# A change to a kernel

A Trainium2 kernel in raw Bass. Each change is traced through the code before it is run; then its result is given, and at the end why.

## The inputs

From the reference program:

~~~python
D_MODEL = 1024
BATCH = 1
SEQ = 512
DEPTH = 1
PLE_DIM = 256
M_HEADS = 4
M_HEAD_DIM = 128
M_WIDTH = M_HEADS * M_HEAD_DIM
M_CONV = 4
M_CHUNK = 64
DA_HEADS = 4
DA_HEAD_DIM = 64
DA_V_DIM = 2 * DA_HEAD_DIM
DA_QK_WIDTH = DA_HEADS * 2 * DA_HEAD_DIM
DA_WIDTH = DA_HEADS * DA_V_DIM
Q_BLOCK = 128
REL_BUCKETS = 32
REL_MAX_DIST = 128
D_FF = 2816
FFN_CONV = 3
N_BRANCHES = 2
EPS = 1e-6
NEG_BIG = -1e30
SPLITS = (M_WIDTH, M_WIDTH, M_WIDTH, M_WIDTH, M_HEADS, M_HEADS,
          DA_QK_WIDTH, DA_QK_WIDTH, DA_WIDTH, N_BRANCHES * D_MODEL)
IN_COLS = sum(SPLITS)
_first_inputs = first_inputs
DEPTH_2 = 2
N_MIXERS = 3
BLOCK = 128
NORM_EPS = 1e-6
SB_HEADS = 16
SB_HEAD_DIM = 64
SB_WIDTH = SB_HEADS * SB_HEAD_DIM
MLA_HEADS = 8
MLA_NOPE_DIM = 128
MLA_ROPE_DIM = 64
MLA_QK_DIM = MLA_NOPE_DIM + MLA_ROPE_DIM
MLA_V_DIM = 128
MLA_Q_RANK = 256
MLA_KV_RANK = 128
MLA_WIDTH = MLA_HEADS * MLA_V_DIM
ROPE_THETA = 10000.0
SWA_HEADS = 16
SWA_KV_HEADS = 4
SWA_HEAD_DIM = 64
H_A = 8
def setup_inputs(seed=0):
    out = dict(first_inputs(seed))
    for name, value in second_inputs(seed + 1).items():
        if name != "x":
            out[name + "_2"] = value
    for name, value in third_inputs(seed + 2).items():
        if name != "x":
            out[name + "_3"] = value
    return out
def setup_inputs(seed=0):
    import zlib
    import numpy as np
    out = dict(_drawn_inputs(seed))
    spreads = {}
    factors = {'m_conv_b': 7.518,
     'norm_ple_g': 8.0,
     'l0_norm_2': 8.0,
     'l1_norm_2': 8.0,
     'l1_q_a_norm_2': 8.0,
     'l1_kv_a_norm_2': 8.0,
     'l1_q_head_norm_2': 8.0,
     'l1_k_head_norm_2': 8.0,
     'norm_post_g_3': 23.424,
     'b_ada_3': 8.0,
     'norm_pre_g_3': 8.0,
     'sgu_ln_g_3': 6.527,
     'sgu_ln_b_3': 6.444,
     'sgu_b_3': 6.519,
     'fox_b_f_3': 3.939,
     'gnorm_a_g_3': 5.737,
     'gnorm_b_g_3': 5.94}
    for name, (base, spread) in spreads.items():
        noise = np.random.default_rng([zlib.crc32(name.encode()), seed]).standard_normal(out[name].shape)
        drawn = base * np.exp(spread * noise) if base else spread * noise
        out[name] = __import__('jax').numpy.asarray(drawn.astype(out[name].dtype))
    for name, factor in factors.items():
        out[name] = (out[name] * factor).astype(out[name].dtype)
    return out
~~~

## The kernel

This version passes the check below. Parts that the changes do not touch are left out, as marked.

~~~python
from contextlib import ExitStack
import numpy as np
import concourse.bass as bass
from concourse import mybir
F32 = mybir.dt.float32
F32R = mybir.dt.float32r
ALU = mybir.AluOpType
ACT = mybir.ActivationFunctionType
AX = mybir.AxisListType
P = 128
S = 512
D = 1024
DT = D // P
NQ = S // P
# ... lines 15 to 24 left out
MLA_HEADS, MLA_ROPE = 8, 64
MLA_QK = 128 + MLA_ROPE
Q_RANK, KV_RANK = 256, 128
FOX_HEADS, FOX_D = 8, 64
# ... lines 29 to 36 left out
PCOLS = dict(
# ... lines 38 to 40 left out
    eps=1, eps2=1, eps_da=1, rel=4)
# ... lines 42 to 61 left out
G_FF = G_FFN2 + 3 * CH
G_U, G_VG, G_FV, G_FQK, G_OUT4 = (G_FF + 1, G_FF + 4), G_FF + 2, G_FF + 5, G_FF + 7, G_FF + 11
FOX_TILES = FOX_HEADS * NQ
# ... lines 65 to 72 left out
G_FFN3 = G_OUT4 + 4
NPANEL = G_FFN3 + 3 * CH
ARENA_N = 17472
def build(nc, x_in, p_in, par_in, con_in, hot_in, rows_in, sguw_in, w_in, ada_in, rel_tmp, out, stage):
    with ExitStack() as ctx:
# ... lines 78 to 80 left out
        def sem(name):
            if name not in sems:
                sems[name] = ctx.enter_context(nc.semaphore(name))
            return sems[name]
# ... lines 85 to 87 left out
        YH = sb("YH", [P, DT, S], F32R)
        YL = sb("YL", [P, DT, S], F32R)
# ... lines 90 to 98 left out
        COLS = sb("COLS", [P, 64])
        SHIFT = sb("SHIFT", [P, 48], F32R)
        ARENA = sb("ARENA", [P, ARENA_N])
        PS = ctx.enter_context(nc.psum_tensor("PS", [P, 8, S], F32))
        PSF = PS[:, :, :].rearrange("p b n -> p (b n)")
        def par(name, i=0, rows=slice(0, P)):
            return PAR[rows, bass.ds(POFF[name] + i, 1)]
        def con(name):
            return CON[:, COFF[name]:COFF[name] + CCOLS[name]]
        IDENT, ONES, CAUSAL, NEGM = (con(n) for n in ("ident", "ones", "causal", "neg"))
# ... lines 109 to 122 left out
            def tiles(self, k, n=S):
                return self(k * n).rearrange("p (k n) -> p k n", k=k)
# ... lines 125 to 166 left out
        RAW = QKT0 = a.tiles(4)
        QKT = [QKT0, a.tiles(4)]
        RK, KBASE = a(S), a(S)
        PB, PT = a.tiles(2), a.tiles(2)
        RQ = PB[:, 0, :]
        a = Carve()
        GSQ = ARENA[:, 0:8 * S].rearrange("p (k n) -> p k n", k=8)
        UG, VGT, FV = a.tiles(4), a.tiles(NQ, 512), a.tiles(NQ, 512)
        LNB, SGW, SGB = a.tiles(2), a(1024).rearrange("p (h i) -> p h i", h=8), a(512).rearrange("p (q i) -> p q i", q=4)
        YA, YB = a.tiles(4), a.tiles(4)
        FQ, FK = a.tiles(2), a.tiles(2)
# ... lines 178 to 183 stand in the diff
            return PS[rows, b, :]
        @block.sync
        def _(sp):
            sp.dma_start(PAR[:, :], par_in).then_inc(sem("par_dma"), 16)
            sp.dma_start(WT[0][:, 0:PANEL // 2], w_in[0][:, 0:PANEL // 2]).then_inc(sem("w_dma0"), 16)
            for q in range(4):
                sp.dma_start(X[:, 2 * q:2 * q + 2, :], x_in[:, 2 * q:2 * q + 2, :]).then_inc(sem(f"x_dma{q}"), 16)
            sp.dma_start(CON[:, :], con_in).then_inc(sem("con_dma"), 16)
            sp.dma_start(WT[1][:, :], w_in[1]).then_inc(sem("w_dma1"), 16)
            def panel(g, s):
                sp.wait_ge(sem("w_lo"), g - 1)
# ... lines 195 to 241 left out
        def _(pe):
            n = dict(sq=0, acc=0, h=0, pending=False)
            tiles = [0]
            def open_panel(g):
                pe.wait_ge(sem("w_lo"), g + 1)
                return g
            def take():
                t = tiles[0]
                tiles[0] += 1
                b = t % 2
                if t >= 2:
                    pe.wait_ge(sem(f"a_free{b}"), t // 2)
                return b
            def exact3(o, w, r, first, last):
                i0 = nc.tensor.matmul(o, w[0], r[0], start=first, stop=False, skip_group_check=True)
                nc.tensor.matmul(o, w[0], r[1], start=False, stop=False, skip_group_check=True)
                i2 = nc.tensor.matmul(o, w[1], r[0], start=False, stop=last, skip_group_check=True)
# ... lines 259 to 265 left out
            def feature_tiles(g, s, kt, ncol, rh, rl, cols, base=0, first_of_panel=True, bank=None, done="a_done"):
# ... lines 267 to 275 left out
            def token_tiles(g, s, kt, ncol, width, nt):
                per = S // width
                for t0 in range(0, NQ, per):
                    for c in range(0, ncol, width):
# ... lines 280 to 288 left out
                        i2.then_inc(sem("a_done"), 1)
            h_hi, h_lo = (lambda k: HH[:, k, :]), (lambda k: HL[:, k, :])
            y_hi, y_lo = (lambda k: YH[:, k, :]), (lambda k: YL[:, k, :])
            def square(k):
                pe.wait_ge(sem("sq_ready"), n["sq"] + k + 1)
                i = nc.tensor.matmul(psb(3), ONES, SQP[:, k, :], start=k == 0, stop=k == DT - 1, skip_group_check=True)
# ... lines 295 to 297 left out
            def post_sum(bank, meanwhile):
# ... lines 299 to 302 left out
                for k in range(POST_ACC, DT):
# ... lines 304 to 306 left out
                    for t in range(NQ):
                        m = nc.tensor.matmul(PS[:, bank + t, 0:1], part[:, P * t:P * (t + 1)], ONES[:, 0:1], start=k == POST_ACC,
                                             stop=k == DT - 1, skip_group_check=True)
# ... lines 310 to 313 left out
            def shift_sums(g, c, m, o, opens=False):
                pe.wait_ge(sem("shift_ready"), 1)
                for k in range(DT):
                    w, v = wtile(g % 2, DT, 256, k, c, c + P) if g != G_FF else wtile(g % 2, DT, P, k, c, c + P), \
                        SHIFT[:, 16 * m + 2 * k:16 * m + 2 * k + 2]
                    i0 = nc.tensor.matmul(PS[:, o, 0:2], w[0], v, start=k == 0, stop=False, skip_group_check=True)
                    nc.tensor.matmul(PS[:, o, 0:2], w[1], v, start=False, stop=k == DT - 1, skip_group_check=True)
# ... lines 321 to 334 left out
            def raw_tile(g, c, b, src=(HH, HL), ncol=256, opens=False, sums=None, last=False, shift=None, warm=0):
# ... lines 336 to 339 left out
                for k in range(DT):
                    h_tile(k)
                    w = wtile(s, DT, ncol, k, c, c + P)
                    i0 = nc.tensor.matmul(psb(b), w[0], src[0][:, k, :], start=k == 0, stop=False, skip_group_check=True)
                    i1 = nc.tensor.matmul(psb(b), w[0], src[1][:, k, :], start=False, stop=False, skip_group_check=True)
                    i2 = nc.tensor.matmul(psb(b), w[1], src[0][:, k, :], start=False, stop=k == DT - 1, skip_group_check=True)
# ... lines 346 to 349 left out
                    if sums == "tiles":
# ... lines 351 to 353 left out
                i2.then_inc(sem("a_done"), 1)
# ... lines 355 to 370 left out
            def out_gemm(g0, src, ready):
                for g in range(g0, g0 + 4):
                    open_panel(g)
                    for c in (0, P):
# ... lines 375 to 381 left out
                        i2.then_inc(sem("a_done"), 1)
# ... lines 383 to 385 left out
            def out_step(g, src, ready, c, b, k):
                pe.wait_ge(sem(ready), k + 1)
                i0, i2 = exact3(psb(b), wtile(g % 2, 8, 256, k, c, c + P), (src[0][:, k, :], src[1][:, k, :]), k == 0, k == DT - 1)
                if c == 0 and k == 0:
                    used(g, i0)
                if k == DT - 1:
                    i2.then_inc(sem("a_done"), 1)
# ... lines 393 to 438 left out
            def vd_tile(q, half):
# ... lines 440 to 450 left out
                i2.then_inc(sem("a_done"), 1)
# ... lines 452 to 477 left out
            def da_panel(v):
# ... lines 479 to 482 left out
                for step in range(DA_STEPS[i], DA_STEPS[i + 1]):
# ... lines 484 to 491 left out
                    if k == DT - 1:
                        i2.then_inc(sem("a_done"), 1)
            def da_score(v):
# ... lines 495 to 499 left out
                for c in range(2):
                    r = slice(64 * c, 64 * c + 64)
                    m = nc.tensor.matmul(PS[:, b + c, 0:w], QB_[r, h % 2, P * j:w], KB_[r, h % 2, 0:w], start=True, stop=False,
                                         skip_group_check=True)
                pe.wait_ge(sem("dbias_ready"), h + 1)
                o = 512 * (h % 2) + 384 - P * j
                for c in range(2):
                    for part in (LBH, LBL):
                        m = nc.tensor.matmul(PS[:, b + c, 0:w], FLIP_R, part[:, o:o + w], start=False, stop=part is LBL,
                                             skip_group_check=True)
# ... lines 510 to 520 left out
            def da_squares(h):
                b = take()
                pe.wait_ge(sem("dsq_ready"), h + 1)
                nc.tensor.matmul(psb(b), ONES, SQB_, start=True, stop=True).then_inc(sem("a_done"), 1)
# ... lines 525 to 559 left out
            def ffn(g0, sums="one", shift=None, raws=2, src=(HH, HL)):
                t0 = tiles[0]
                def up(c, par_g):
                    raw = isinstance(c, int) and c == 0
                    for q in range(4):
# ... lines 565 to 570 left out
                        if not (isinstance(t, int) and t < 2):
                            pe.wait_ge(sem(f"a_free{b}"), (t0 + q) // 2 + 2 * c)
                        if raw and q < raws:
                            raw_tile(g, P * (q % 2), b, src, opens=q % 2 == 0 and (q > 0 or sums != "tiles"), sums=None if q else sums,
                                     last=src[0] is HH and q == raws - 1,
                                     shift=None if shift is None or (sums == "tiles" and not q) else (shift, SHIFT_BANKS[shift][q]),
                                     warm=WARM if sums == "tiles" and not q else 0)
# ... lines 578 to 585 left out
                        i2.then_inc(sem("a_done"), 1)
# ... lines 587 to 628 left out
            for p in range(SB_PAIRS):
                pe.wait_ge(sem("sqk_ready"), 2 * (p + 1))
                for i in (1, 3, 2, 0):
                    if p and i == 0:
                        pe.wait_ge(sem("so_read"), p)
                    for e in range(2):
                        b0, r = 2 + 3 * e, slice(64 * e, 64 * e + 64)
                        z = PSF[:, S * b0 + ZOFF[i]:S * b0 + ZOFF[i] + BLK[i]]
                        nc.tensor.matmul(z, SK_[r, p % 2, P * i:P * (i + 1)], SQ_[r, p % 2, P * i:S], start=i != 3, stop=False,
                                         skip_group_check=True)
# ... lines 639 to 649 left out
                else:
                    open_panel(G_OUT2)
                    ob = take(), take()
# ... lines 653 to 668 left out
                if p < SB_PAIRS - 1:
                    for k in range(5, 8):
                        i0, i2 = exact3(psb(bk), wtile(g % 2, 8, 256, k, P, 2 * P), (h_hi(k), h_lo(k)), False, k == 7)
                    i2.then_inc(sem("a_done"), 1)
                pe.wait_ge(sem("sa_ready"), 2 * p + 2)
                for i in range(NQ):
                    for e in range(2):
                        w = 2 * p + e
                        m = nc.tensor.matmul(PS[64 * e:64 * e + 64, 2, P * i:S], SV[:, i, 64 * w:64 * w + 64],
                                             AZ[e][:, ZOFF[i]:ZOFF[i] + BLK[i]], start=i == 0, stop=i == NQ - 1, skip_group_check=True)
                m.then_inc(sem("so_ready"), 1)
            for e in range(2):
                out_step(G_OUT2, (YH, YL), "sy_ready", P * e, ob[e], DT - 1)
            for g in range(G_OUT2 + 1, G_OUT2 + 4):
                open_panel(g)
# ... lines 684 to 689 left out
            for k0, k1 in ((0, 2), (2, 3)):
# ... lines 691 to 693 left out
                m.then_inc(sem("a_done"), 1)
            for g in range(G_MLG + 1, G_MLG + 4):
                raw_panel(g)
            def mla_v(t0, t1):
                s = G_MLV % 2
                for t in range(t0, t1):
                    for c in range(2):
                        b = take()
                        i0, i2 = exact3(psb(b), (YH[:, LAT + 2, P * t:P * (t + 1)], YL[:, LAT + 2, P * t:P * (t + 1)]),
# ... lines 703 to 705 left out
                        i2.then_inc(sem("a_done"), 1)
            def mla_proj(h, rope):
                g = mlh(h)
                ql = (lambda k: YH[:, LAT + k, :]), (lambda k: YL[:, LAT + k, :])
                kl = (lambda k: YH[:, LAT + 2, :]), (lambda k: YL[:, LAT + 2, :])
                if rope:
                    feature_tiles(g, g % 2, 2, 256, *ql, (P,), first_of_panel=False)
                else:
                    open_panel(g)
                    feature_tiles(g, g % 2, 2, 256, *ql, (0,))
                    feature_tiles(g, g % 2, 1, P, *kl, (0,), base=512, first_of_panel=False)
            def mla_sums(h):
                b = take()
                pe.wait_ge(sem("hc_ready"), h + 1)
                for k in (0, 2):
                    for t in range(NQ):
                        m = nc.tensor.matmul(PS[:, b, 2 * k + t:2 * k + t + 1], SQR[:, k, P * t:P * (t + 1)], ONES[:, 0:1],
                                             start=True, stop=True, skip_group_check=True)
                m.then_inc(sem("a_done"), 1)
            def mla_spread(h):
                b = take()
                pe.wait_ge(sem("hdiag_ready"), h + 1)
                for t in range(NQ):
                    m = nc.tensor.matmul(PS[:, b, P * t:P * (t + 1)], ONES, RK[:, P * t:P * (t + 1)], start=True, stop=True,
                                         skip_group_check=True)
                m.then_inc(sem("a_done"), 1)
            def mla_score(v):
                h, j = divmod(v, NQ)
# ... lines 734 to 738 left out
                if v >= 2:
                    pe.wait_ge(sem("pe_exp"), v - 1)
                nc.tensor.matmul(o, QK[:, 0, q], QK[:, 2, k], start=True, stop=False, skip_group_check=True)
                nc.tensor.matmul(o, QK[:, 1, q], QK[:, 3, k], start=False, stop=False, skip_group_check=True)
                nc.tensor.matmul(o[:, P * j:P * (j + 1)], IDENT_R, NEGM_R, start=False, stop=True, skip_group_check=True)\
                    .then_inc(sem("s_ready"), 1)
            def mla_values(v):
                h, j = divmod(v, NQ)
# ... lines 747 to 749 left out
                for kb in range(j + 1):
                    m = nc.tensor.matmul(PS[:, 6 + h % 2, P * j:P * (j + 1)], LV[:, kb, P * h:P * (h + 1)], PT[:, v % 2, P * kb:P * (kb + 1)],
                                         start=kb == 0, stop=kb == j, skip_group_check=True)
                if j == NQ - 1:
                    m.then_inc(sem("o_ready"), 1)
# ... lines 755 to 757 left out
            open_panel(G_MLV)
# ... lines 759 to 764 left out
            n["att"] = NQ * MLA_HEADS
            ob = {}
            mla_score(0)
            for v in range(n["att"]):
                h, j = divmod(v, NQ)
                if v + 1 < n["att"]:
                    mla_score(v + 1)
                if j == 0 and h + 1 < MLA_HEADS:
                    mla_sums(h + 1)
                if j == 1 and h + 1 < MLA_HEADS:
                    mla_spread(h + 1)
                if j >= 2 and h + 2 < MLA_HEADS:
                    mla_proj(h + 2, j == 3)
                pe.wait_ge(sem("pn_ready"), v + 1)
                if v >= 2:
                    pe.wait_ge(sem("pt_ready"), v - 1)
                for kb in range(j + 1):
                    m = nc.tensor.transpose(PS[:, 4 + v % 2, P * kb:P * (kb + 1)], PB[:, v % 2, P * kb:P * (kb + 1)], IDENT)
# ... lines 783 to 785 left out
            mla_values(n["att"] - 1)
            out_gemm(G_OUT3, (YH, YL), "mly_ready")
            ffn(G_FFN2, shift=0)
            def shift_ahead(g, m):
                open_panel(g)
# ... lines 791 to 793 left out
            raw_tile(G_FF, 0, take(), ncol=P, sums="tiles", warm=WARM)
            g = open_panel(G_U[0])
# ... lines 796 to 806 left out
            for q in range(4):
                b = take()
                for t in range(NQ):
                    for e in range(2):
                        hd = 2 * q + e
                        m = nc.tensor.matmul(PS[64 * e:64 * e + 64, b, P * t:P * (t + 1)], VGT[:, t, 64 * hd:64 * hd + 64], SGW[:, hd, :],
                                             start=True, stop=True, skip_group_check=True)
                m.then_inc(sem("a_done"), 1)
            fq = dict(b=0)
            def fox_panel(v):
# ... lines 817 to 820 left out
                for step in range(FOX_STEPS[i], FOX_STEPS[i + 1]):
                    c, k = divmod(step, DT)
                    if step == 0:
                        open_panel(g)
# ... lines 825 to 829 left out
                    if k == DT - 1:
                        i2.then_inc(sem("a_done"), 1)
            def fox_score(v):
                w, j = divmod(v, NQ)
                p, e = divmod(w, 2)
                r, q, k = slice(64 * e, 64 * e + 64), slice(P * j, P * (j + 1)), slice(0, P * (j + 1))
                o = PS[:, 2 + v % 2, k]
                pe.wait_ge(sem("fqk_ready"), 2 * (p + 1))
                pe.wait_ge(sem("pe_exp"), n["att"] + v - 1)
                nc.tensor.matmul(o, FQ[r, p % 2, q], FK[r, p % 2, k], start=True, stop=False, skip_group_check=True)
                nc.tensor.matmul(o, LBH[:, S + w:S + w + 1].to_broadcast([P, P]), LBH[:, k], start=False, stop=False,
                                 skip_group_check=True)
# ... lines 842 to 856 stand in the diff
                    m = nc.tensor.matmul(psb(b), ONES, GSQ[:, 4 * q + k, :], start=k == 0, stop=k == 3)
                return m
            n["att"] = NQ * MLA_HEADS
            fox_panel(-1)
            pe.wait_ge(sem("ncum_ready"), 1)
            fox_score(0)
            for v in range(FOX_TILES):
                j = v % NQ
                if v + 1 < FOX_TILES:
                    fox_score(v + 1)
# ... lines 867 to 890 stand in the diff
            for g in range(G_OUT4 + 1, G_OUT4 + 4):
                open_panel(g)
                feature_tiles(g, g % 2, 8, 256, y_hi, y_lo, (0, P))
            post_sum(2, lambda: shift_ahead(G_FFN3, 2))
            ffn(G_FFN3, sums="tiles", shift=2)
            def last_add(k, src):
                m = nc.tensor.matmul(psb(LAST_BANKS[k]), IDENT, src[:, k, :], start=src is X, stop=src is not X, skip_group_check=True)
                if src is not X:
                    m.then_inc(sem("last_added"), 1)
            post_sum(0, lambda: (last_add(0, X), last_add(1, X)))
            for k in range(LAST):
# ... lines 902 to 906 left out
        def _(act):
            n = dict(nt=0, ms=0, acc=0, ru=0, rr=0, att=0, x=0)
            tiles = [0]
            def f(o, i, fn, **kw):
                return nc.scalar.activation(o, i, fn, **kw)
# ... lines 912 to 919 left out
            def take():
                t = tiles[0]
                tiles[0] += 1
                act.wait_ge(sem("a_done"), t + 1)
                return t % 2
            def skip(k):
                tiles[0] += k
            def free(i, b):
                i.then_inc(sem(f"a_free{b}"), 1)
# ... lines 929 to 951 left out
            def post_root(bank):
                act.wait_ge(sem("ms_ready"), n["ms"])
                f(COLS[:, 40:44], PS[:, bank:bank + NQ, 0], ACT.Sqrt, scale=1.0 / D, bias=par("eps")).then_inc(sem("root_ready"), 1)
# ... lines 955 to 960 left out
            def sqrt_ahead():
                f(COLS[:, 31:32], par("eps"), ACT.Sqrt)
            def root():
                act.wait_ge(sem("ms_ready"), n["ms"])
                f(NRS, psb(3), ACT.Sqrt, scale=1.0 / D, bias=par("eps")).then_inc(sem("root_ready"), 1)
# ... lines 966 to 970 left out
            def normalise(shift=None, last=None, meanwhile=None):
                for k in range(DT):
                    act.wait_ge(sem("nt_ready"), n["nt"] + k + 1)
                    if last is not None:
                        if k < DT - 1:
                            act.wait_ge(sem("raw_used"), n["ru"] + k + 1)
                        else:
                            act.wait_ge(sem("a_done"), last + 1)
                    if shift is None:
                        i = nc.scalar.copy(HH[:, k, :], NT[:, k % 3, :])
                    else:
                        i = f(HH[:, k, :], NT[:, k % 3, :], ACT.Identity, bias=shift(k))
# ... lines 983 to 988 left out
            def out_gemm(g0, gain):
                for q in range(4):
                    next_panel(g0 + q)
                    skip(2)
# ... lines 993 to 1010 left out
            raw(lambda k: par("norm_mix", k))
# ... lines 1012 to 1014 left out
            skip(1)
# ... lines 1016 to 1027 left out
            f(LROW[4][0:4, :], LROW[4][0:4, :], ACT.Ln, bias=1.0).then_inc(sem("lf_ready"), 1)
# ... lines 1029 to 1042 left out
            skip(2 * M_HEADS)
# ... lines 1044 to 1085 left out
            f(MCOL[:, 3, :], MCOL[:, 3, :], ACT.Sqrt, scale=1.0 / P).then_inc(sem("mrs_ready"), 1)
# ... lines 1087 to 1090 left out
            def qk_copy(g, Q, K, w, name, scale=1.0):
                next_panel(g)
                for dst, sc in ((Q, scale), (K, 1.0)):
                    b = take()
                    f(dst[:, w % 2, :], psb(b), ACT.Copy, scale=sc).then_inc(sem(f"a_free{b}"), 1)
# ... lines 1096 to 1186 left out
            def ffn(g0, conv, shift=None, opened=False):
# ... lines 1188 to 1190 left out
                def mid(c):
                    for q in range(2):
# ... lines 1193 to 1195 left out
                        else:
                            act.wait_ge(sem("a_done"), t0 + 4 * c + q + 1)
# ... lines 1198 to 1258 left out
            def raw_final(k):
                fresh(k)
                f(YH[:, k, :], X[:, k, :], ACT.Copy, scale=COLS[:, 32 + k:33 + k]).then_inc(sem("hh_ready"), 1)
# ... lines 1262 to 1264 left out
                f(SQ2[:, (k - 1) % 2, :] if k else ACC2, X[:, k, :], ACT.Square, scale=par("norm_final", k)).then_inc(sem("sq_ready2"), 1)
            act.wait_ge(sem("gg_ready"), 1)
            for k in range(DT):
# ... lines 1268 to 1272 left out
                f(PSG[:, k % 2, :], psb(b), ACT.Sigmoid).then_inc(sem(f"a_free{b}"), 1)
# ... lines 1274 to 1280 left out
            f(NRS, NRS, ACT.Sqrt, scale=1.0 / D, bias=par("eps2")).then_inc(sem("root_ready"), 1)
            f(FIRST, psb(3), ACT.Sqrt, scale=1.0 / D, bias=par("eps")).then_inc(sem("first_ready"), 1)
# ... lines 1283 to 1295 left out
            for p in range(SB_PAIRS):
# ... lines 1297 to 1303 left out
                for e in range(2):
                    f(AZ[e], AZ[e], ACT.Ln, bias=1.0).then_inc(sem("sln_ready"), 1)
# ... lines 1306 to 1323 left out
            out_gemm(G_OUT2, lambda k: par("l1_norm", k))
# ... lines 1325 to 1342 left out
            free(f(RQ, psb(b), ACT.Sqrt, scale=1.0 / Q_RANK, bias=par("eps")), b)
            b = take()
            free(f(RK, psb(b), ACT.Sqrt, scale=1.0 / KV_RANK, bias=par("eps")), b)
# ... lines 1346 to 1353 left out
            def mla_proj(h, kinds="qkr"):
                for k, g in ((0, "qn_g"), (2, "kn_g")):
# ... lines 1356 to 1359 left out
                    free(f(QKT[h % 2][:, k, :], psb(b), ACT.Copy, scale=par(g)), b)
# ... lines 1361 to 1363 left out
            def mla_root(h):
                b = take()
                free(f(COLS[:, 32 + 8 * (h % 2):40 + 8 * (h % 2)], PS[:, b, 0:8], ACT.Sqrt, scale=1.0 / MLA_QK, bias=par("eps")), b)
                act.drain().then_inc(sem("hroot_ready"), 1)
            def mla_exp(v):
                h, j = divmod(v, NQ)
# ... lines 1370 to 1373 left out
                f(PB[:, v % 2, 0:P * (j + 1)], PS[:, 2 + v % 2, 0:P * (j + 1)], ACT.Exp, scale=COLS[:, c:c + 1],
                  bias=COLS[:, 16 + j:17 + j], accum_out=COLS[:, j:j + 1]).then_inc(sem("pe_exp"), 1)
# ... lines 1376 to 1381 left out
            skip(1)
            next_panel(mlh(1))
            mla_proj(1)
            n["att"] = NQ * MLA_HEADS
            mla_exp(0)
            for v in range(n["att"]):
                h, j = divmod(v, NQ)
                if j == 2 and h + 2 < MLA_HEADS:
                    mla_proj(h + 2, "q")
                if j == 1 and h + 1 < MLA_HEADS:
                    skip(1)
                if v + 1 < n["att"]:
                    mla_exp(v + 1)
                if j == 0 and h + 1 < MLA_HEADS:
                    mla_root(h + 1)
                if j == 2 and h + 2 < MLA_HEADS:
                    mla_proj(h + 2, "k")
                if j == 3 and h + 2 < MLA_HEADS:
# ... lines 1400 to 1402 left out
                if j == 3 and h + 2 < MLA_HEADS:
# ... lines 1404 to 1410 left out
            skip(1)
            next_panel(G_U[0])
            b = take_raw()
            free(f(UG[:, 0, :], psb(b), ACT.Gelu_apprx_tanh, bias=COLS[:, 28:29]), b)
            def u_last():
                b = take_raw()
                free(f(UG[:, 1, :], psb(b), ACT.Gelu_apprx_tanh, bias=COLS[:, 29:30]), b)
                next_panel(G_VG)
            normalise(lambda k: MOD[:, 24 + k:25 + k], last=tiles[0], meanwhile=u_last)
            act.dma_start(LNB, rows_in[:, 0:1024].rearrange("p (k n) -> p k n", k=2)).then_inc(sem("rows_dma"), 16)
# ... lines 1421 to 1425 left out
            f(NCUM[0:8, :], NCUM[0:8, :], ACT.Ln, bias=1.0).then_inc(sem("fl_ready"), 1)
# ... lines 1427 to 1437 left out
            f(STAT[:, 40:44], STAT[:, 40:44], ACT.Sqrt, bias=par("eps")).then_inc(sem("lr_ready"), 1)
            for q in range(2):
                v_panel(G_FV + q, FV, 256 * q)
            qk_copy(G_FQK, FQ, FK, 0, "fqk_ready")
            skip(4)
# ... lines 1443 to 1450 left out
                    free(nc.scalar.copy((FQ if i == 2 else FK)[:, p % 2, :], psb(b)), b)
                if i == 6:
                    act.drain().then_inc(sem("fqk_ready"), 2)
            def fox_exp(v):
                j = v % NQ
                act.wait_ge(sem("nm_ready"), n["att"] + v + 1)
                act.wait_ge(sem("ptr_ready"), n["att"] + v - 1)
                f(PB_[:, v % 2, 0:P * (j + 1)], PS[:, 2 + v % 2, 0:P * (j + 1)], ACT.Exp, scale=FOX_D ** -0.5,
                  bias=COLS[:, 16 + j:17 + j], accum_out=COLS[:, j:j + 1]).then_inc(sem("pe_exp"), 1)
            def gate_square(q, k, src):
                f(GSQ[:, 4 * q + k, :], src[:, k, :], ACT.Square).then_inc(sem("gsq_ready"), 1)
# ... lines 1462 to 1468 stand in the diff
                act.drain().then_inc(sem("groot_ready"), 1)
            n["att"] = NQ * MLA_HEADS
            fox_panel(-1)
            fox_exp(0)
            for v in range(FOX_TILES):
                j = v % NQ
# ... lines 1475 to 1486 stand in the diff
                act.wait_ge(sem("ptr_ready"), n["att"] + v + 1)
                nc.scalar.copy(PT_[:, v % 2, 0:P * (j + 1)], PS[:, 4 + v % 2, 0:P * (j + 1)]).then_inc(sem("pt_ready"), 1)
            act.wait_ge(sem("fo_read"), 4)
            gate_square(1, 3, YB)
            gate_root(1)
            for k in range(4):
                act.wait_ge(sem("gn_ready"), k + 1)
                nc.scalar.copy(YH[:, 4 + k, :], YB[:, k, :]).then_inc(sem("gh_ready"), 1)
            for q in range(4):
                next_panel(G_OUT4 + q)
                skip(2)
# ... lines 1498 to 1511 left out
        def _(dve):
            n = dict(root=0, hh=0, sq=0, att=0)
            tiles = [0]
            ts, tt, stt = nc.vector.tensor_scalar, nc.vector.tensor_tensor, nc.vector.scalar_tensor_tensor
            def take():
                t = tiles[0]
                tiles[0] += 1
                dve.wait_ge(sem("a_done"), t + 1)
                return t % 2
            def skip(k):
                tiles[0] += k
            def free(i, b):
                i.then_inc(sem(f"a_free{b}"), 1)
# ... lines 1525 to 1564 left out
            def split(src, k, done=None):
                nc.vector.tensor_copy(YH[:, k, :], src)
                dve.drain()
                i = tt(YL[:, k, :], src, YH[:, k, :].bitcast(F32), ALU.subtract)
# ... lines 1569 to 1590 left out
            def conv(dst, b, taps, bias, w):
                ts(dst, psb(b), w(taps - 1), bias, ALU.mult, ALU.add)
# ... lines 1593 to 1600 left out
            mix = lambda k: par("norm_mix", k)
# ... lines 1602 to 1609 left out
            free(ts(li, PS[0:4, b, :], par("b_i", 0, slice(0, 4)), None, ALU.add), b)
# ... lines 1611 to 1615 left out
            ts(z, z, par("b_f", 0, slice(0, 4)), None, ALU.add)
            dve.drain()
            log_sigmoid_begin(z, az, "az_ready")
            ts(z, z, 0.0, None, ALU.min)
# ... lines 1620 to 1633 left out
            ts(nm, li, -1.0, None, ALU.mult)
# ... lines 1635 to 1637 left out
            skip(2 + 4)
            def m_conv(h, q):
# ... lines 1640 to 1643 left out
                i = conv(CQ[:, q, :], b, M_CONV, par("conv_b", k), lambda j: par("conv_w", 8 * j + k))
# ... lines 1645 to 1740 left out
            def da_softmax(v):
# ... lines 1742 to 1746 left out
                ts(COLS[:, 16 + p:18 + p], COLS[:, 20 + p:22 + p], -1.0, None, ALU.mult).then_inc(sem("dnm_ready"), 1)
# ... lines 1748 to 1836 left out
            def ffn(gain, shift, conv_on, dst, m=0):
# ... lines 1838 to 1844 left out
                def raw_gate(q):
                    dve.wait_ge(sem("a_done"), t0 + q + 1)
# ... lines 1847 to 1850 left out
                def up(c, q0=0, q1=4):
                    if conv_on:
                        for q in range(q0, q1):
                            b = (t0 + q) % 2
                            dve.wait_ge(sem("a_done"), t0 + 4 * c + q + 1)
# ... lines 1856 to 1863 left out
                    else:
                        dve.drain()
                        for q in range(2):
                            dve.wait_ge(sem("a_done"), t0 + 4 * c + 2 + q + 1)
# ... lines 1868 to 2062 left out
            def mla_diag(h):
# ... lines 2064 to 2068 left out
                tt(RK.rearrange("p (t n) -> p t n", t=NQ), IDENT.unsqueeze(1).to_broadcast([P, NQ, P]),
                   COLS[:, c + 4:c + 8].unsqueeze(2).to_broadcast([P, NQ, P]), ALU.mult).then_inc(sem("hdiag_ready"), 1)
                ts(COLS[:, c:c + 4], COLS[:, c:c + 4], MLA_QK ** -0.5, None, ALU.mult)
# ... lines 2072 to 2078 left out
            def mla_softmax(v):
                h, j = divmod(v, NQ)
# ... lines 2081 to 2084 left out
                ts(COLS[:, 16 + j:17 + j], COLS[:, 20 + j:21 + j], COLS[:, c:c + 1], -1.0, ALU.mult, ALU.mult).then_inc(sem("nm_ready"), 1)
            def mla_scale(v):
                h, j = divmod(v, NQ)
                dve.wait_ge(sem("pe_exp"), v + 1)
                nc.vector.reciprocal(COLS[:, 4 + j:5 + j], COLS[:, j:j + 1])
                dve.drain()
                ts(PB[:, v % 2, 0:P * (j + 1)], PB[:, v % 2, 0:P * (j + 1)], COLS[:, 4 + j:5 + j], None, ALU.mult).then_inc(sem("pn_ready"), 1)
            def mla_out(h):
                dve.wait_ge(sem("o_ready"), h + 1)
# ... lines 2094 to 2096 left out
            skip(2)
            mla_rope(0)
            skip(4)
            mla_diag(0)
            skip(4)
            mla_keys(0)
            skip(2)
# ... lines 2104 to 2106 left out
            for v in range(NQ * MLA_HEADS):
                h, j = divmod(v, NQ)
                if v + 1 < NQ * MLA_HEADS:
# ... lines 2110 to 2112 left out
                    if j == 2 and h + 1 < MLA_HEADS:
                        mla_keys(h + 1)
                    mla_scale(v + 1)
                if j == 0 and h + 1 < MLA_HEADS:
                    mla_diag(h + 1)
                if j == 2 and h + 2 < MLA_HEADS:
                    skip(2)
                if j == 3 and h + 2 < MLA_HEADS:
                    mla_rope(h + 2)
            mla_out(MLA_HEADS - 1)
            n["att"] = NQ * MLA_HEADS
# ... lines 2124 to 2128 left out
            def post_factor():
# ... lines 2130 to 2134 left out
                tt(NRS.rearrange("p (t n) -> p t n", t=NQ), IDENT.unsqueeze(1).to_broadcast([P, NQ, P]),
# ... lines 2136 to 2165 left out
            z = YB[0:8, 1, :]
            free(ts(z, PS[0:8, b, :], COLS[0:8, 30:31], par("fox_bf", 0, slice(0, 8)), ALU.add, ALU.add), b)
# ... lines 2168 to 2176 left out
            ts(z, z, 0.0, None, ALU.min)
            nc.vector.memset(YB[0:8, 0, :], 1.0)
# ... lines 2179 to 2182 left out
            nc.vector.tensor_tensor_scan(NCUM[0:8, :], YB[0:8, 0, :], z, 0.0, ALU.mult, ALU.add)
            dve.drain()
            ts(NCUM[0:8, :], NCUM[0:8, :], -float(FOX_D) ** 0.5, None, ALU.mult)
# ... lines 2186 to 2195 left out
            skip(4)
# ... lines 2197 to 2209 left out
            for t in range(NQ):
                ts(VGT[:, t, :], VGT[:, t, :], STAT[:, 24 + 2 * t:25 + 2 * t], STAT[:, 44 + t:45 + t], ALU.subtract, ALU.mult)
            dve.drain()
            for t in range(NQ):
                tt(VGT[:, t, :], VGT[:, t, :], LNB[:, 0, :], ALU.mult)
            dve.drain()
            for t in range(NQ):
                tt(VGT[:, t, :], VGT[:, t, :], LNB[:, 1, :], ALU.add).then_inc(sem("ln_ready"), 1)
            skip(2 + 4 + 2)
            for q in range(4):
                b = take()
                bias = SGB[:, q, :].unsqueeze(1).to_broadcast([P, NQ, P])
                free(tt(YA[:, q, :].rearrange("p (t i) -> p t i", t=NQ), PS[:, b, :].rearrange("p (t i) -> p t i", t=NQ), bias, ALU.add), b)
            dve.wait_ge(sem("ug_ready"), 1)
            dve.drain()
            for q in range(4):
                i = tt(YA[:, q, :], YA[:, q, :], UG[:, q, :], ALU.mult)
            dve.drain().then_inc(sem("ya_ready"), 1)
            def fox_softmax(v):
                j = v % NQ
                dve.wait_ge(sem("s_ready"), n["att"] + v + 1)
# ... lines 2231 to 2263 stand in the diff
                    stt(out=YB[:, k, :], in0=YB[:, k, :], scalar=par("gn_b", k), in1=LNB[:, 1, :], op0=ALU.mult, op1=ALU.mult)\
                        .then_inc(sem("gn_ready"), 1)
                if k:
                    dve.wait_ge(sem("gh_ready"), k)
                    dve.drain()
                    tt(YL[:, 3 + k, :], YB[:, k - 1, :], YH[:, 3 + k, :].bitcast(F32), ALU.subtract).then_inc(sem("gy_ready"), 1)
            for k in range(DT):
                b = take()
                free(nc.vector.tensor_copy(ACC[:, k, :], psb(b)), b)
                new()
# ... lines 2274 to 2299 left out
def weight_stream(a):
# ... lines 2301 to 2328 left out
    vp = pack(ukv, [cols(*[(256 * h + P, 256 * h + 256) for h in range(MLA_HEADS)])])
    qp = pack(uq, [cols((MLA_QK * h, MLA_QK * h + MLA_QK), (MLA_QK * h + 160, MLA_QK * h + 192), (MLA_QK * h + 128, MLA_QK * h + 160))
                   for h in range(MLA_HEADS)])
    kp = pack(ukv, [cols((256 * h, 256 * h + P)) for h in range(MLA_HEADS)])
    for h in range(MLA_HEADS):
# ... lines 2334 to 2350 left out
def param_table(a):
# ... lines 2352 to 2369 left out
    t[:, POFF["eps"]] = EPS
# ... lines 2371 to 2432 left out
~~~

## The check

Each version is built for the chip and then run in the instruction-level simulator with its race detector on. The run must end, and the outputs must be finite and agree with the reference within bounds. A version can fail by a data race, a semaphore race, a deadlock, NaN or inf, wrong values, a read of memory that it has not written, or a refusal by the build. The simulator fills memory that was never written with NaN and refuses most reads of bytes that still belong to an earlier tile.

## Change 1, to the kernel above

~~~diff
--- before.py
+++ after.py
@@ -178,6 +178,7 @@
         PB_, PT_ = a.tiles(2), a.tiles(2)
         NCUM = YB[:, 2, :]
         STAT = a(64)
+        OTF = a.tiles(NQ, P)
         n_panels = NPANEL
         block = ctx.enter_context(nc.Block())
         def psb(b, rows=slice(0, P)):
@@ -842,15 +843,20 @@
                 nc.tensor.matmul(o[:, q], IDENT_R, NEGM_R, start=False, stop=True, skip_group_check=True).then_inc(sem("s_ready"), 1)
             def fox_values(v):
                 w, j = divmod(v, NQ)
-                p, e = divmod(w, 2)
+                c = P * j + 64 * (w % 2)
                 pe.wait_ge(sem("pt_ready"), n["att"] + v + 1)
-                if p >= 2:
-                    pe.wait_ge(sem("fo_read"), p - 1)
+                if v >= 2:
+                    pe.wait_ge(sem("fn_ready"), v - 1)
                 for kb in range(j + 1):
-                    m = nc.tensor.matmul(PS[64 * e:64 * e + 64, 6 + p % 2, P * j:P * (j + 1)], FV[:, kb, 64 * w:64 * w + 64],
-                                         PT_[:, v % 2, P * kb:P * (kb + 1)], start=kb == 0, stop=kb == j, skip_group_check=True)
-                if j == NQ - 1:
-                    m.then_inc(sem("o_ready"), 1)
+                    m = nc.tensor.matmul(PS[:, 6 + v % 2, c:c + 64], PT_[:, v % 2, P * kb:P * (kb + 1)], FV[:, kb, 64 * w:64 * w + 64],
+                                         start=kb == 0, stop=kb == j, skip_group_check=True)
+                m.then_inc(sem("fo_ready"), 1)
+            def fox_turn(p):
+                b = take() if p < 3 else 3
+                pe.wait_ge(sem("fn_ready"), 8 * (p + 1))
+                for t in range(NQ):
+                    m = nc.tensor.transpose(PS[:, b, P * t:P * (t + 1)], OTF[:, t, :], IDENT)
+                m.then_inc(sem("a_done" if p < 3 else "ft_ready"), 1)
             def gate_sums(q, ks, b):
                 for k in ks:
                     pe.wait_ge(sem("gsq_ready"), 4 * q + k + 1)
@@ -867,24 +873,28 @@
                 fox_panel(v)
                 if v == 6:
                     gate_sums(0, range(4), take()).then_inc(sem("a_done"), 1)
-                if v >= FOX_TILES - 8:
-                    e, k = divmod(v - FOX_TILES + 8, 4)
+                if FOX_TILES - 6 <= v < FOX_TILES - 2:
+                    k = v - FOX_TILES + 6
                     if k == 0:
-                        if e == 0:
-                            open_panel(G_OUT4)
-                        ob[e] = take()
-                    out_step(G_OUT4, (YH, YL), "gy_ready", P * e, ob[e], k)
-                pe.wait_ge(sem("pn_ready"), n["att"] + v + 1)
+                        open_panel(G_OUT4)
+                        for e in range(2):
+                            ob[e] = take()
+                    for e in range(2):
+                        out_step(G_OUT4, (YH, YL), "gy_ready", P * e, ob[e], k)
+                pe.wait_ge(sem("pe_exp"), n["att"] + v + 1)
                 pe.wait_ge(sem("pt_ready"), n["att"] + v - 1)
                 for kb in range(j + 1):
                     m = nc.tensor.transpose(PS[:, 4 + v % 2, P * kb:P * (kb + 1)], PB_[:, v % 2, P * kb:P * (kb + 1)], IDENT)
                 m.then_inc(sem("ptr_ready"), 1)
                 if v:
                     fox_values(v - 1)
-            pe.wait_ge(sem("fo_read"), 3)
-            gate_sums(1, range(3), 6)
+                if v >= 9 and v % 8 == 1:
+                    fox_turn(v // 8 - 1)
+            pe.wait_ge(sem("pe_exp"), n["att"] + FOX_TILES)
+            gate_sums(1, range(3), 2)
             fox_values(FOX_TILES - 1)
-            gate_sums(1, (3,), 6).then_inc(sem("gsum_ready"), 1)
+            fox_turn(3)
+            gate_sums(1, (3,), 2).then_inc(sem("gsum_ready"), 1)
             for e in range(2):
                 for k in range(4, DT):
                     out_step(G_OUT4, (YH, YL), "gy_ready", P * e, ob[e], k)
@@ -1462,7 +1472,7 @@
             def gate_root(q):
                 if q:
                     act.wait_ge(sem("gsum_ready"), 1)
-                    f(LNB[:, 1, :], psb(6), ACT.Sqrt, scale=1.0 / 512, bias=par("eps"))
+                    f(LNB[:, 1, :], psb(2), ACT.Sqrt, scale=1.0 / 512, bias=par("eps"))
                 else:
                     b = take()
                     free(f(LNB[:, 0, :], psb(b), ACT.Sqrt, scale=1.0 / 512, bias=par("eps")), b)
@@ -1475,12 +1485,14 @@
                 if v + 1 < FOX_TILES:
                     fox_exp(v + 1)
                 fox_panel(v)
+                if v >= 9 and v % 8 == 1:
+                    skip(1)
                 if 2 <= v < 6:
                     act.wait_ge(sem("ya_ready"), 1)
                     gate_square(0, v - 2, YA)
                 if v == 6:
                     gate_root(0)
-                if v >= 8 and v % 8 == 1:
+                if v >= 8 and v % 8 == 3:
                     p = v // 8 - 1
                     act.wait_ge(sem("fo_read"), p + 1)
                     gate_square(1, p, YB)
@@ -2231,33 +2243,47 @@
                 nc.vector.tensor_reduce(COLS[:, 20 + j:21 + j], PS[:, 2 + v % 2, 0:P * (j + 1)], AX.X, ALU.max)
                 dve.drain()
                 ts(COLS[:, 16 + j:17 + j], COLS[:, 20 + j:21 + j], -(FOX_D ** -0.5), None, ALU.mult).then_inc(sem("nm_ready"), 1)
-                dve.wait_ge(sem("pe_exp"), n["att"] + v + 1)
+            def fox_scale(v):
+                w, j = divmod(v, NQ)
+                c = 64 * (w % 2)
+                dve.wait_ge(sem("fo_ready"), v + 1)
                 nc.vector.reciprocal(COLS[:, 4 + j:5 + j], COLS[:, j:j + 1])
                 dve.drain()
-                ts(PB_[:, v % 2, 0:P * (j + 1)], PB_[:, v % 2, 0:P * (j + 1)], COLS[:, 4 + j:5 + j], None, ALU.mult).then_inc(sem("pn_ready"), 1)
+                ts(OTF[:, j, c:c + 64], PS[:, 6 + v % 2, P * j + c:P * j + c + 64], COLS[:, 4 + j:5 + j], None, ALU.mult).then_inc(sem("fn_ready"), 1)
             def fox_out(p):
-                dve.wait_ge(sem("o_ready"), MLA_HEADS + 2 * p + 2)
-                nc.vector.tensor_copy(YB[:, p, :], psb(6 + p % 2)).then_inc(sem("fo_read"), 1)
+                if p < 3:
+                    skip(p < 2)
+                    b = take()
+                    nc.vector.tensor_copy(YB[:, p, :], psb(b)).then_inc(sem("fo_read"), 1)
+                    dve.drain().then_inc(sem(f"a_free{b}"), 1)
+                    skip(p < 2)
+                else:
+                    dve.wait_ge(sem("ft_ready"), 1)
+                    nc.vector.tensor_copy(YB[:, p, :], psb(3)).then_inc(sem("fo_read"), 1)
             def gate_root(q):
                 dve.wait_ge(sem("groot_ready"), q + 1)
                 nc.vector.reciprocal(LNB[:, q, :], LNB[:, q, :])
                 dve.drain()
             n["att"] = NQ * MLA_HEADS
             fox_softmax(0)
+            skip(3)
             for v in range(FOX_TILES):
                 if v + 1 < FOX_TILES:
                     fox_softmax(v + 1)
                 if v == 7:
                     gate_root(0)
-                if v and v % 8 == 0:
+                if v >= 9 and v % 8 == 2:
                     fox_out(v // 8 - 1)
+                if v >= 2:
+                    fox_scale(v - 2)
                 if 8 < v < 13:
                     k = v - 9
                     stt(out=YA[:, k, :], in0=YA[:, k, :], scalar=par("gn_a", k), in1=LNB[:, 0, :], op0=ALU.mult, op1=ALU.mult)
                     dve.drain()
                     split(YA[:, k, :], k, "gy_ready")
+            fox_scale(FOX_TILES - 2)
+            fox_scale(FOX_TILES - 1)
             fox_out(3)
-            skip(2 * 4 - 2 + 1)
             gate_root(1)
             for k in range(5):
                 if k < 4:
~~~

### Trace

1. Hunks in diff order.
- Carve: adds `OTF = a.tiles(NQ, P)`, 512 columns of ARENA.
- PE `fox_values`: operands are swapped. Output is `PS[:, 6 + v % 2, c:c + 64]`, with a `fn_ready` wait and a `fo_ready` increment per v.
- PE `fox_turn`: transposes OTF into a `take()` bank, or bank 3 for p = 3.
- PE loop: `ob` takes move to v = 26. The `pn_ready` wait becomes `pe_exp`. Turns run at v = 9, 17, 25. The second gate sum moves from bank 6 to bank 2.
- ACT: `gate_root(1)` reads bank 2. `skip(1)` is added at v = 9, 17, 25. `gate_square(1, p)` moves to v = 11, 19, 27.
- DVE: softmax loses its scaling half. `fox_scale` writes OTF, `fox_out` takes a tile, and the skips are redistributed.

2. Space. UG, VGT and FV take 6144. LNB 1024, SGW 1024 and SGB 512 bring it to 8704. YA and YB reach 12800, FQ and FK 14848, PB_ and PT_ 16896, STAT 16960, OTF 17472. In bytes this is 69888 per partition, and `ARENA_N = 17472` gives 69888. It fits exactly, provided the unseen carve lines add nothing, and SBUF itself does not grow.

3. Is the product right? The transposes put P's block kb into PT_ as [key, query]. With PT_ stationary and FV[key, 64] moving, the output is [query, 64], unnormalised. `fox_scale` multiplies by 1/COLS[:, j] per partition, which is the query's row sum. OTF[q, j, 64e+d] transposed gives [64e+d, q] at column P*t, the layout the old code built at `PS[64*e:..., P*j:...]`. The algebra agrees. The output is 64 fp32 columns in one bank. `fox_scale` has one PSUM input and an SBUF output, so it is legal on the Vector engine. The transpose of OTF with IDENT has the form already used on PB_.

4. Banks 6 and 7. Values(2) writes bank 6 after `fn_ready` >= 1, which is scale(0). Values(31) waits for 30, which is scale(29). Each start clears bits only in a bank whose former group has been read. Both rules hold for a first, a middle and the last trip. Some earlier users of bank 7 lie in left-out lines; the PE has since waited on `ncum_ready`.

5. Is COLS[:, j] overwritten before the late reciprocal? exp(v+4) is its next writer. It waits for `nm_ready` of softmax(v+4), issued in DVE trip v+3. Scale(v) is issued in trip v+2, and its `dve.drain()` follows the reciprocal. For v = 0, scale(0) is in trip 2, softmax(4) in trip 3. Safe.

6. Softmax lost its `pe_exp` wait. It writes COLS[:, 16+j], last read by exp(v-4). Its `s_ready` wait implies score(v), which waited `pe_exp` >= v-1, hence exp(v-2). That orders the rewrite. The score banks depend on the same wait.
The row sum reaches `fox_scale` through exp, the PE's `pe_exp` wait, `ptr_ready`, `pt_ready` and `fo_ready`. PB_ is now read only by the PE, and exp(v) waits `ptr_ready` >= v-1, which protects the buffer. PT_ keeps its old order: values(v-2) is issued before transpose(v), and the Trainium skill's TensorE page says matmuls complete in program order.

7. Tile numbering, counted from the first fox panel tile. The removed `skip(2 * 4 - 2 + 1)` confirms six panel tiles and one gate tile.
- PE: FQ1 = 0, FK1 = 1, gate = 2 at v = 6, FQ2 = 3, turn(0) = 4, FK2 = 5, FQ3 = 6, turn(1) = 7, FK3 = 8, turn(2) = 9, ob = 10 and 11.
- DVE: `skip(3)`; fox_out(0) skips 3, takes 4, skips 5; fox_out(1) skips 6, takes 7, skips 8; fox_out(2) takes 9. The output loop begins at 10.
- ACT: 0, 1, 2, then FQ2 = 3, skip 4, FK2 = 5, FQ3 = 6, skip 7, FK3 = 8, skip 9.
This needs ACT to take FQ2 no later than v = 9 and PE to start FK2 only after v = 9. `FOX_STEPS` and the line defining `i` are left out. The prelude `fox_panel(-1)` on both engines suggests a period starting at v = 7, so that `i == 2` is v = 9 and `i == 6` is v = 13. If instead i were v % 8, ACT would skip before FQ2 and misread banks. The printed lines favour the first reading without proving it.

8. Does any turn deadlock? Turn(0) in PE trip 9 waits `fn_ready` >= 8, scale(7), in DVE trip 9. That trip first needs score(10), issued earlier in PE trip 9, and then `fo_ready` >= 8, issued in PE trip 8. It proceeds. Values(8) in trip 9 needs scale(6), DVE trip 8. fox_out(0) in DVE trip 10 follows softmax(11), whose score is in PE trip 10, after the turn.
At v = 26, take 11 needs tile 9 freed by fox_out(2) in DVE trip 26, after softmax(27); score(27) precedes the takes on PE. No cycle there.

9. OTF reuse. Scale(8) overwrites OTF[:, 0, 0:64] in DVE trip 10, and `fox_out(0)` stands just before it with `take()` waiting for the turn's `a_done`. The same holds at 18 and 26. The turn reads only after 8, 16, 24 or 32 `fn_ready` increments, so all eight halves are written.

10. `a_free` has mixed incrementers, ACT and DVE. Each PE take requires every earlier tile of its bank freed, so no two increments can stand for each other. The drain after the YB copy carries the free, so the copy has ended.

11. Gate output order. `gy_ready` 1 to 4 come from DVE trips 9 to 12, long before v = 26. `out_step` alternates two banks, each with its own start at k = 0, and `used` fires only for c = 0, k = 0. Gate_square(1, 0) at ACT v = 11 waits fo_read from DVE trip 10; exp(12) ahead of it needs DVE trip 11. Both are reachable.

12. Ending. After `pe_exp` for all 32, banks 2 and 3 have no reader left. Gate sums go to 2. Values(31) needs scale(29), DVE trip 31. Turn(3) to bank 3 needs scale(31), placed before `fox_out(3)`. The last gate sum waits for gate_square(1, 3), fed by `fo_read` 4, which needs only turn(3), already issued. ACT reads bank 2 while DVE reads bank 3: different banks.
Later writes to banks 2 and 3 follow `gy_ready` 8, which follows both reads. The removed `o_ready` and `pn_ready` increments have no printed later wait.

13. Weighing. No fault is established in the printed lines. The riskiest new access is scale(8)'s write of OTF against turn(0)'s read, closed by the `take()` in `fox_out(0)` ahead of `fox_scale(v - 2)`. The remaining doubt is the hidden panel schedule of step 7; a mismatch would most likely give wrong values or a race. The forecast is a pass.

Verdict before the run: it passes the check (chance of passing: 80 in 100).

### Result

The version passed the check. It also gave the right result on a Trainium2 chip.

## Why change 1 passed

A near version failed with a data race:

~~~text
PsumBankConflict: PSUM bank conflict (core 0): DVE READ(PS) and the earlier PE WRITE(PS) both use PSUM bank 6, partitions 0-31, and nothing orders them: the earlier instruction is PE instruction #8728 and engine DVE is only synchronized with PE instructions through #8717.
Prior Instruction I-7730 :  PE Matmult out=[dt.float32@PS_set+3200:[[4096, 128], [1, 64]]] in=[dt.float32@ARENA_set+4608:[[17472, 128], [1, 64]], dt.float32@ARENA_set+16512:[[17472, 128], [1, 128]]] start_tensor_calc=False stop_tensor_calc=True tile_size=(128, 128) tile_position=(0, 0)  update:S[fo_ready]++1
[cut]
~~~

From that version to this one (the hunks that bear on the fault; 4 others are left out):

~~~diff
--- before.py
+++ after.py
@@ -849,14 +849,13 @@
                     pe.wait_ge(sem("fn_ready"), v - 1)
                 for kb in range(j + 1):
-                    m = nc.tensor.matmul(PS[:, 6, c:c + 64], PT_[:, v % 2, P * kb:P * (kb + 1)], FV[:, kb, 64 * w:64 * w + 64],
+                    m = nc.tensor.matmul(PS[:, 6 + v % 2, c:c + 64], PT_[:, v % 2, P * kb:P * (kb + 1)], FV[:, kb, 64 * w:64 * w + 64],
                                          start=kb == 0, stop=kb == j, skip_group_check=True)
                 m.then_inc(sem("fo_ready"), 1)
             def fox_turn(p):
+                b = take() if p < 3 else 3
                 pe.wait_ge(sem("fn_ready"), 8 * (p + 1))
-                if p:
-                    pe.wait_ge(sem("fo_read"), p)
                 for t in range(NQ):
-                    m = nc.tensor.transpose(PS[:, 7, P * t:P * (t + 1)], OTF[:, t, :], IDENT)
-                m.then_inc(sem("ft_ready"), 1)
+                    m = nc.tensor.transpose(PS[:, b, P * t:P * (t + 1)], OTF[:, t, :], IDENT)
+                m.then_inc(sem("a_done" if p < 3 else "ft_ready"), 1)
             def gate_sums(q, ks, b):
                 for k in ks:
@@ -2248,8 +2250,15 @@
                 nc.vector.reciprocal(COLS[:, 4 + j:5 + j], COLS[:, j:j + 1])
                 dve.drain()
-                ts(OTF[:, j, c:c + 64], PS[:, 6, P * j + c:P * j + c + 64], COLS[:, 4 + j:5 + j], None, ALU.mult).then_inc(sem("fn_ready"), 1)
+                ts(OTF[:, j, c:c + 64], PS[:, 6 + v % 2, P * j + c:P * j + c + 64], COLS[:, 4 + j:5 + j], None, ALU.mult).then_inc(sem("fn_ready"), 1)
             def fox_out(p):
-                dve.wait_ge(sem("ft_ready"), p + 1)
-                nc.vector.tensor_copy(YB[:, p, :], psb(7)).then_inc(sem("fo_read"), 1)
+                if p < 3:
+                    skip(p < 2)
+                    b = take()
+                    nc.vector.tensor_copy(YB[:, p, :], psb(b)).then_inc(sem("fo_read"), 1)
+                    dve.drain().then_inc(sem(f"a_free{b}"), 1)
+                    skip(p < 2)
+                else:
+                    dve.wait_ge(sem("ft_ready"), 1)
+                    nc.vector.tensor_copy(YB[:, p, :], psb(3)).then_inc(sem("fo_read"), 1)
             def gate_root(q):
                 dve.wait_ge(sem("groot_ready"), q + 1)
~~~

The place most likely to break is PE's write of one product tile while DVE still reads the last. `fox_values(v)` waits only for `fn_ready` >= v - 1, which proves `fox_scale(v - 2)` finished and says nothing of `fox_scale(v - 1)`. `PS[:, 6 + v % 2, c:c + 64]` gives adjacent v different banks, so that wait covers exactly the previous user of the bank.

The near version wrote and read `PS[:, 6, ...]` for every v. Its message decodes to v = 1. The output at 3200 is 6*512 + 128, so c = 128; FV's offset 4608 is kb = 1, w = 0; the PT_ offset 16512 is slot 1, kb = 1. For v = 1 there is no `fn_ready` wait at all. The DVE read of bank 6 is likely `fox_scale(0)`, synchronized through #8717, likely the `s_ready` increment of `fox_score(3)`, while #8728 writes columns 128 to 191 of the same bank.

Disjoint columns do not help: the Trainium skill's PSUM page makes bank × quadrant the unit of conflict, and the message names bank 6, partitions 0-31. Moving the products into bank 7 also required the turns to leave it, hence `b = take() if p < 3 else 3`.

The trace in hindsight. The forecast was right. Step 4 decided it: values(2) waits for scale(0), and adjacent values use different banks. It left the overlap of values(1) with scale(0), the near version's fault, implicit in `6 + v % 2`. Recounted: ARENA 17472 columns; three fox_out calls and the skips bring DVE to tile 10, where `ob` begins; scale(8) follows `fox_out(0)` in trip 10. Step 7 rested on the left-out `FOX_STEPS` and the meaning of i, and step 4 on the unseen place of `ncum_ready`. The pass, and the right result on the chip, settle both doubts for this program.

To carry over. When a wait in a PE-to-DVE pipeline proves only the reader two steps back, check that consecutive outputs lie in different PSUM banks, since disjoint columns of one bank × quadrant still conflict. If that needs a bank already in use, recount the tile numbers of the displaced user on every engine.
